# A change to a kernel

A Trainium2 kernel in raw Bass. Each change is traced through the code before it is run; then its result is given, and at the end why.

## The inputs

From the reference program:

~~~python
D_MODEL = 1024
BATCH = 1
SEQ = 256
DEPTH = 2
DEC_BATCH = 8
DEC_SEQ = 1
PAST_LEN = 1024
PAGE_SIZE = 128
N_A_LAYERS = DEPTH // 2
N_B_LAYERS = DEPTH - N_A_LAYERS
CHUNK = 128
GATE_WIDTH = 2 * D_MODEL
N_GATE_GROUPS = 8
GROUP_WIDTH = GATE_WIDTH // N_GATE_GROUPS
HEAD_DIM = 128
N_HEADS = D_MODEL // HEAD_DIM
ROT_DIM = HEAD_DIM // 4
ROPE_THETA = 500000.0
MOBA_BLOCK = 256
MOBA_TOPK = 3
Q_BLOCK = 64
N_EXPERT_GROUPS = 4
EXPERTS_PER_GROUP = 4
N_EXPERTS = N_EXPERT_GROUPS * EXPERTS_PER_GROUP
EXPERT_TOPK = 2
EXPERT_FF = D_MODEL // 2
EPS = 1e-6
kernel_name = 'hybrid_gmlp_moba_hmoe_step'
~~~

The reference program's inputs, by name, type and shape:

~~~text
x_prompt: float32 [1, 256, 1024]
x_sample: float32 [8, 1, 1024]
cache_k: float32 [80, 128, 8, 128]
cache_v: float32 [80, 128, 8, 128]
page_table: int32 [8, 8]
a_norm_g: float32 [1, 1024]
a_w_in: float32 [1, 1024, 4096]
a_ln_g: float32 [1, 2048]
a_ln_b: float32 [1, 2048]
a_w_s: float32 [1, 8, 128, 128]
a_b_s: float32 [1, 8, 128]
a_w_out: float32 [1, 2048, 1024]
kv_norm_g: float32 [1024]
w_kv: float32 [1024, 2048]
k_norm_g: float32 [128]
b_norm_g: float32 [1, 1024]
b_w_q: float32 [1, 1024, 1024]
q_norm_g: float32 [1, 128]
b_w_o: float32 [1, 1024, 1024]
moe_norm_g: float32 [2, 1024]
moe_w_rg: float32 [2, 1024, 4]
moe_b_rg: float32 [2, 4]
moe_w_re: float32 [2, 1024, 16]
moe_b_re: float32 [2, 16]
moe_w_gate: float32 [2, 16, 1024, 512]
moe_w_up: float32 [2, 16, 1024, 512]
moe_w_down: float32 [2, 16, 512, 1024]
~~~

## The kernel

This version passes the check below. Parts that the changes do not touch are left out, as marked.

~~~python
from contextlib import ExitStack
import concourse.bass as bass
from concourse import mybir
F32, I32 = mybir.dt.float32, mybir.dt.int32
ACT, ALU, AX = mybir.ActivationFunctionType, mybir.AluOpType, mybir.AxisListType
P = 128
D = 1024
KT = D // P
NP_TOK, NS = 256, 8
T = NP_TOK + NS
TILES = [(0, P), (P, P), (2 * P, NS)]
GW = 2 * D
CT = GW // P
# ... lines 14 to 21 stand in the diff
NPAGE, PAGE, NBLK = 8, 128, 4
CAP = 64
LIMIT = CAP
EPS = 1e-6
# ... lines 26 to 32 stand in the diff
    at, off = {}, 0
    for name, n in [("ident", P), ("ones", P), ("earlier", P), ("causal", 3 * P), ("iota", CAP), ("rot", ROT),
                    ("cos", T), ("sin", T), ("pick", 2 * NBLK), ("first", EPG), ("blk", NBLK), ("valid", 3)]:
# ... lines 36 to 38 left out
def constants():
# ... lines 40 to 53 left out
    half = ROT // 2
# ... lines 55 to 73 left out
class Chain:
    def __init__(self, eng, sem):
        self.eng, self.sem, self.base, self.n = eng, sem, 0, 0
    def ran(self, ins):
        self.n += 1
        return ins.then_inc(self.sem, 1)
    def wait(self):
        self.eng.wait_ge(self.sem, self.base + self.n)
    def link(self, ins):
        self.ran(ins)
        self.wait()
def wait_for(eng, sem, n):
    if not isinstance(n, int) or n > 0:
        eng.wait_ge(sem, n)
def bc(ap, shape):
    return ap.to_broadcast(list(shape))
def program(nc, a, o):
    ctx = ExitStack()
    with ctx:
        def sb(name, shape, dt=F32):
            return ctx.enter_context(nc.sbuf_tensor(name, list(shape), dt))
        def sem(name):
            return ctx.enter_context(nc.semaphore(name))
        W = sb("ring", [P, 8, SLOT])
        xT = sb("xT", [P, KT, T])
        CL, CN = const_layout()
        C = sb("consts", [P, CN])
        def const(name):
            off, n = CL[name]
            return C[:, off:off + n]
        ident, ones, earlier = const("ident"), const("ones"), const("earlier")
        gains = sb("gains", [P, 5, KT])
        G_A, G_M, G_KV, G_B = 0, 1, 3, 4
        hgain = sb("hgain", [P, 2])
# ... lines 108 to 112 left out
        rms, rstd = roots[:, 0, :], roots[:, 1, :]
# ... lines 114 to 118 left out
        def region(off, *shape):
            n = 1
            for s in shape:
                n *= s
            assert off + n <= ARENA, (off, n)
            v = A[:, off:off + n]
            if len(shape) == 1:
                return v
            names = "abc"[:len(shape)]
            return v.rearrange(f"p ({' '.join(names)}) -> p {' '.join(names)}", **dict(zip(names, shape)))
# ... lines 129 to 172 left out
        sgD = region(2112, T)
        heD = region(2376, FT, T)
        gb = region(3432, 3, P)
# ... lines 176 to 182 stand in the diff
        rmh = region(15120, T)
        rsh = region(15384, T)
        turned = region(11520, T)
        vTh = region(14592, 2, T)
        vTs = region(15384, H, NS)
        own = region(15448, H, NS)
# ... lines 189 to 205 stand in the diff
        V_BANKS = (0, 1, 3, 7, 4, 5, 6)
        def turn_bank(k):
            return PB[2 if k == 0 else V_BANKS[k - 1]]
# ... lines 209 to 215 left out
            return PB[j % 4]
        def y_bank(i, j):
# ... lines 218 to 231 stand in the diff
            for s in range(first, first + slots):
                filled[s] += each * times
        def expert_stages(l):
# ... lines 235 to 238 left out
            stage(f"up{l}", UP[l], times=NPAIR - 1)
            stage(f"down{l}", DOWN[l], times=NPAIR - 1)
        stage("v", 0, 4)
# ... lines 242 to 249 stand in the diff
            stage(f"V{s}", V_SLOT[s], each=64)
        stage("w_o", W_O)
        expert_stages(1)
        full = [sem(f"full{s}") for s in range(8)]
        def arrived(eng, name, slot, nth=1, each=16):
            eng.wait_ge(full[slot], before[name][slot] + each * nth)
        c_load, g_load, page_load = sem("c_load"), sem("g_load"), sem("page_load")
        x_load = [sem(f"x_load{t}") for t in range(3)]
        ss0_set, ss0_made, ss0_by_dve, rms0_made = (sem(n) for n in ["ss0_set", "ss0_made", "ss0_by_dve", "rms0_made"])
        xn_made, xn_turned, v_first = sem("xn_made"), sem("xn_turned"), sem("v_first")
        hx_by_dve, hx_by_act = sem("hx_by_dve"), sem("hx_by_act")
        ga_load, ws_load = sem("ga_load"), sem("ws_load")
        eps_set, wr_made, ws_masked = sem("eps_set"), sem("wr_made"), sem("ws_masked")
        ws_turned, ws_kept = sem("ws_turned"), sem("ws_kept")
        x_turned, x_kept = sem("x_turned"), sem("x_kept")
        sq_made, ss_out, rms_made, rstd_made, h_made = (sem(n) for n in
# ... lines 266 to 271 left out
        vec, v_rows_out, vec_own = sem("vector_steps"), sem("v_rows_out"), sem("own_weights_made")
        stored, y_stored = sem("stored"), sem("y_stored")
# ... lines 274 to 276 left out
        lgT_out, lgT_made, lg_out, hr_out, hr_kept = (sem(n) for n in ["lgT_out", "lgT_made", "lg_out", "hr_out", "hr_kept"])
        gates_made = sem("gates_made")
        soft_in, soft_out, chose_made, rank_out, many_set, moe_done = (sem(n) for n in [
            "soft_in", "soft_out", "chose_made", "rank_out", "many_set", "moe_done"])
        gate_out, up_out, down_out = (pair_of(n) for n in ["gate_out", "up_out", "down_out"])
# ... lines 282 to 288 left out
        vecD = pair_of("vector_steps_all")
        kq_out, kq_sq, kq_ss, kq_rms, kq_normed, kq_rot, kq_made = (sem(n) for n in [
# ... lines 291 to 297 stand in the diff
            sem(n) for n in ["qb_out", "s_made", "gs_out", "pm_made", "pm_turned", "dg_made", "mb_out",
                             "sc_made", "se_made", "rs_made", "den_out"])
        pv_out, ov_made, o_out, att_made = sem("pv_out"), sem("ov_made"), sem("o_out"), sem("att_made")
        wo_out, wo_added = sem("wo_out"), sem("wo_added")
        y_turned, yr_made, yr_late = sem("y_turned"), sem("yr_made"), sem("yr_late")
        block = ctx.enter_context(nc.Block())
        def w_rows(ap, k):
            return ap.rearrange("(p k) n -> p k n", k=k)
        def slot(s, k):
            return W[:, s, :].rearrange("p (k n) -> p k n", k=k)
        @block.sync
        def _(sp):
            for t in range(2):
                sp.dma_start(xr[:, t, :], a["x_prompt"][0, t * P:(t + 1) * P, :]).then_inc(x_load[t], 16)
# ... lines 312 to 324 left out
            def experts(layer):
# ... lines 326 to 349 left out
                def load_pair(i, gate_slot):
                    sp.wait_ge(gate_out[layer], i - 1)
                    load(i, gate_slot, gate, KT)
                    sp.wait_ge(up_out[layer], i)
                    load(i, UP[layer], up, KT)
                    sp.wait_ge(down_out[layer], i)
# ... lines 356 to 359 left out
            sp.wait_ge(u_out, CT)
            experts(0)
            def load_square(w, first):
                for q in range(2):
# ... lines 364 to 374 stand in the diff
                    page = sp.value_load(pages[0:1, s * NPAGE + g:s * NPAGE + g + 1],
                                         min_val=0, max_val=pool.shape[0] - 1)
# ... lines 377 to 392 stand in the diff
                sp.wait_ge(yr_made, t + 1)
                sp.wait_ge(yr_late, t + 1)
                dst = o["y_prompt"][0, t0:t0 + n, :] if t < 2 else o["y_sample"].rearrange("b s d -> (b s) d")
# ... lines 396 to 402 stand in the diff
            pool.dma_start(C[:, 2 * P:CN], a["consts"][:, 2 * P:CN]).then_inc(g_load, 16)
            pool.dma_start(wsr, a["a_w_s"][0].rearrange("g t s -> t g s")).then_inc(ws_load, 16)
            pool.dma_start(bs.rearrange("p g t -> p (g t)"), a["a_b_s"].rearrange("a g t -> a (g t)").partition_broadcast(P))\
                .then_inc(g_load, 16)
            for i, g in ((G_M, a["moe_norm_g"][0]), (G_M + 1, a["moe_norm_g"][1]), (G_KV, a["kv_norm_g"]),
                         (G_B, a["b_norm_g"][0])):
                pool.dma_start(gains[:, i, :], g.rearrange("(p k) -> p k", k=KT)).then_inc(g_load, 16)
            pool.dma_start(hgain[:, 0:1], a["k_norm_g"].rearrange("(p k) -> p k", k=1)).then_inc(g_load, 16)
            pool.dma_start(hgain[:, 1:2], a["q_norm_g"][0].rearrange("(p k) -> p k", k=1)).then_inc(g_load, 16)
# ... lines 412 to 437 left out
            def moe(l):
# ... lines 439 to 445 left out
                with pool.Else():
# ... lines 447 to 459 left out
                    with pool.Fori(1, NPAIR // 2) as q:
                        weigh(q, 0)
# ... lines 462 to 479 stand in the diff
            act.dma_start(C[:, 0:2 * P], a["consts"][:, 0:2 * P]).then_inc(c_load, 16)
            act.dma_start(gains[:, G_A, :], a["a_norm_g"][0].rearrange("(p k) -> p k", k=KT)).then_inc(ga_load, 16)
# ... lines 482 to 484 left out
            def square_and_root(n, sq, ready, base):
                load_table(ACT.Sqrt)
                for k in range(KT):
                    act.wait_ge(ready, base + k + 1)
                    nc.scalar.activation(sq[:, k, :], xT[:, k, :], ACT.Square).then_inc(sq_made, 1)
# ... lines 490 to 495 left out
            for t, n in ((0, P), (2, NS)):
# ... lines 497 to 504 left out
                lo, hi = (0, 1) if t == 0 else (1, 3)
# ... lines 506 to 522 left out
            def moe(l):
                load_table(ACT.Exp)
                for i in range(6):
                    half, t = divmod(i, 3)
# ... lines 527 to 552 left out
                with act.Else():
                    def pair(i, next_four):
# ... lines 555 to 561 left out
                        act.wait_ge(down_out[l], i + 1)
                        nc.scalar.activation(*rows_of(0), ACT.Copy).then_inc(dr_lo[l], 1)
# ... lines 564 to 567 left out
                    pair(NPAIR - 1, None)
                act.nop()
            act.wait_ge(stored, 32)
# ... lines 571 to 595 stand in the diff
                    nc.scalar.activation(p3[:, lo:lo + n], s3[:, lo:lo + n], ACT.Exp, bias=mx3[:, q:q + 1],
                                         scale=SCALE, accum_out=rs3[:, q:q + 1]).then_inc(ps_exp, 1)
            def keep_pT(h):
                act.wait_ge(pT_out, h + 1)
                if h:
                    act.wait_ge(po_out, h)
                nc.scalar.activation(pT3, PB[1][:, 0:3 * P], ACT.Copy).then_inc(pT_made, 1)
# ... lines 603 to 616 stand in the diff
                                     PB[2][:, 0:2 * P].rearrange("p (t d) -> p t d", t=2), ACT.Copy)\
                    .then_inc(v_rows_kept, 1)
# ... lines 619 to 652 stand in the diff
            act.wait_ge(y_turned, 2)
            for t, (_, n) in enumerate(TILES):
                nc.scalar.activation(y_half(t, n, 1), PB[3 + t][0:n, :].rearrange("q (k p) -> q k p", k=4), ACT.Copy)\
                    .then_inc(yr_late, 1)
        @block.tensor
        def _(pe):
            mm, tr = nc.tensor.matmul, nc.tensor.transpose
# ... lines 660 to 793 left out
            def moe(l, h_before):
# ... lines 795 to 804 left out
                def rows(i):
                    half, t = divmod(i, 3)
                    t0, n = TILES[t]
                    if i >= 4:
                        pe.wait_ge(hr_kept, 6 * l + i - 3)
                    for q in range(4):
                        if t == 0:
                            pe.wait_ge(h_made, h_before + 4 * half + q + 1)
                        last = tr(PB[4 + i % 4][0:n, q * P:(q + 1) * P], hT[:, 4 * half + q, t0:t0 + n], ident)
                    last.then_inc(hr_out, 1)
# ... lines 815 to 884 left out
                with pe.Else():
# ... lines 886 to 901 left out
                    def pair(i, odd, nth):
# ... lines 903 to 906 left out
                        own = CAP * 2 * odd
# ... lines 908 to 946 left out
                        last.then_inc(down_out[l], 1)
# ... lines 948 to 956 left out
                    else:
                        turn_y(KT - 2)
# ... lines 959 to 976 stand in the diff
                    last = mm(v_acc(h)[:, 0:T], slot(W_V + k // 4, 4)[:, k % 4, h * HD:(h + 1) * HD], hk[:, k, :],
                              start=(k == 0), stop=(k == KT - 1))
                last.then_inc(vp_out, 1)
            for g in range(2 * H + 3):
# ... lines 981 to 1023 stand in the diff
                    pe.wait_ge(v_rows_kept, 2 * h)
                for t, (t0, n) in enumerate(TILES):
                    last = tr(PB[2][0:n, t * P:(t + 1) * P], vTh[:, h % 2, t0:t0 + n], ident)
                last.then_inc(v_rows_out, 1)
            def prompt_logits(h):
                if h == 0:
                    pe.wait_ge(vp_kept, 2 * H)
                else:
                    pe.wait_ge(ps_max, h)
# ... lines 1033 to 1039 stand in the diff
                    last = tr(PB[1][:, b * P:(b + 1) * P], p3[:, b * P:(b + 1) * P], ident)
                last.then_inc(pT_out, 1)
            def prompt_values(h):
# ... lines 1043 to 1045 left out
                else:
                    pe.wait_ge(v_rows_kept, 2 * H)
                mm(PB[2][:, 0:2 * P], vrows[:, 0, h * HD:(h + 1) * HD], pT3[:, 0:2 * P], start=True, stop=False)
# ... lines 1049 to 1127 stand in the diff
            for j in range(KT):
                if j >= 2:
                    pe.wait_ge(wo_added, j - 1)
# ... lines 1131 to 1142 left out
        def _(dve):
            v = nc.vector
            steps = Chain(dve, vec)
            link, ran, settle = steps.link, steps.ran, steps.wait
# ... lines 1147 to 1169 left out
            def normed(n, targets):
                dve.wait_ge(rms_made, n + 1)
                v.reciprocal(rstd[:, :], rms[:, :]).then_inc(rstd_made, 1)
                dve.wait_ge(rstd_made, n + 1)
                for dst, g in targets:
                    for k in range(KT):
                        v.scalar_tensor_tensor(out=dst[:, k, :], in0=xT[:, k, :], scalar=gains[:, g, k:k + 1],
                                               in1=rstd[:, :], op0=ALU.mult, op1=ALU.mult).then_inc(h_made, 1)
# ... lines 1178 to 1238 left out
            def moe(l):
# ... lines 1240 to 1335 left out
                with dve.Else():
# ... lines 1337 to 1341 left out
                    def pair(q, second, first=False, last=False):
# ... lines 1343 to 1355 left out
                        dve.wait_ge(down_out[l], i + 1)
# ... lines 1357 to 1365 left out
                dve.nop()
            clear_rows()
# ... lines 1368 to 1397 stand in the diff
                if g == 0:
                    dve.wait_ge(qb_out, 2 * s + half + 1)
                if g % 4 == 0 and half == 0:
                    arrived(dve, f"K{s}", k_slot, each=64)
                for i in range(4):
                    h = 4 * half + i
                    kb = W[:, k_slot, (g % 4) * D + h * HD:(g % 4) * D + (h + 1) * HD]
                    last = v.tensor_tensor_reduce(kb, kb, PB[6 + half][:, i * P:(i + 1) * P], 1.0, 0.0,
# ... lines 1406 to 1412 stand in the diff
                    dve.wait_ge(ps_out, h + 1)
                    if h:
# ... lines 1415 to 1420 left out
                    v.tensor_scalar(mx3, mx3, -SCALE, None, ALU.mult).then_inc(ps_max, 1)
                def blocks():
                    dve.wait_ge(gs_out, s)
# ... lines 1424 to 1430 left out
                    for g in range(2):
                        half = scp.rearrange("p (b g) h -> p b g h", g=2)[:, :, g, :]
                        ran(v.scalar_tensor_tensor(out=half, in0=drop, scalar=NEG, in1=half, op0=ALU.mult, op1=ALU.add))
                    settle()
                    v.tensor_reduce(pmx, scp.rearrange("p g h -> p h g"), AX.X, ALU.max).then_inc(pm_made, 1)
                def maxima():
                    dve.wait_ge(pm_turned, s)
                    link(v.tensor_reduce(hm[0:H, :], PB[5][0:H, 128:256], AX.X, ALU.max))
                    v.tensor_scalar(dg[0:H, :], ident[0:H, 0:H], hm[0:H, 0:1], None, ALU.mult).then_inc(dg_made, 1)
                def shift():
                    dve.wait_ge(mb_out, s)
                    mine = own[:, :, s - 1]
                    link(v.tensor_tensor(mall, PB[3][:, 256:264], mine, ALU.max))
                    ran(v.tensor_tensor(sc[:, c, NPAGE, :], mine, mall, ALU.subtract))
                    ran(v.tensor_tensor(scp, scp, bc(mall.unsqueeze(1), [P, NPAGE, H]), ALU.subtract))
                    settle()
# ... lines 1447 to 1457 stand in the diff
                        .then_inc(rs_made, 1)
                def denominators():
                    dve.wait_ge(den_out, s)
# ... lines 1461 to 1483 stand in the diff
            link(v.tensor_tensor(own_w, own_w, vTs, ALU.mult))
            v.tensor_tensor(aT[:, :, NP_TOK:T], aT[:, :, NP_TOK:T], own_w, ALU.add).then_inc(att_made, 1)
            for j in range(KT):
                dve.wait_ge(wo_out, j + 1)
                v.tensor_tensor(xT[:, j, :], xT[:, j, :], PB[j % 2][:, 0:T], ALU.add).then_inc(wo_added, 1)
# ... lines 1489 to 1513 left out
~~~

## The check

Each version is built for the chip and then run in the instruction-level simulator with its race detector on. The run must end, and the outputs must be finite and agree with the reference within bounds. A version can fail by a data race, a semaphore race, a deadlock, NaN or inf, wrong values, a read of memory that it has not written, or a refusal by the build. The simulator fills memory that was never written with NaN and refuses most reads of bytes that still belong to an earlier tile. The race detector takes semaphore waits and drains, with what follows from them, as order. Queue order serves between TensorE's matmuls and transposes, except in the row-tile case below; on another engine it does not order a compute instruction's write after an earlier compute instruction's read, whatever the distance. It also counts as data races, when nothing orders them, two engines on one PSUM bank and 32-partition quadrant, reads included; two matmuls from different row tiles of one tiling mode into one bank and quadrant; and two Pool instructions in which different Q7 cores both read or both write the same 16 partitions, the cores being counted from each operand's start partition. A wait on an engine's compute instruction covers its earlier compute instructions. Most reads of SBUF or PSUM bytes last written under another tensor's name are refused, padding included.

## Change 1, to the kernel above

~~~diff
--- before.py
+++ after.py
@@ -14,8 +14,8 @@
 NG = 8
 H, HD = 8, 128
 ROT = HD // 4
-V_HEADS = [tuple(range(H))] + [()] * NS
-PROMPT_HEADS = [(), (0,), (1,), (2,), (3,), (4,), (5,), (6, 7), ()]
+V_STEPS = (1, 2, 3)
+PROMPT_HEADS = [(), (), (), (), (0, 1), (2, 3), (4, 5), (6, 7), ()]
 NE, NPAIR, EF = 16, 8, 512
 FT = EF // P
 NGRP, EPG = 4, 4
@@ -26,7 +26,7 @@
 SCALE = HD ** -0.5
 NEG = -1e30
 MIX_AFTER = [6, 7, 9, 10, 12, 13, 14, 15]
-ROWS_AT = [3, 4, 5, 6, 9, 10, 11, 12]
+ROWS_LATER = 11
 SMALL_LOADS = 16
 SLOT = 4096
 def const_layout():
@@ -176,7 +176,7 @@
         gcol = region(3816, T)
         hk, hq = region(0, KT, T), region(2112, KT, T)
         kq = region(4224, 2 * H, T)
-        krows = region(8448, 3, D)
+        krows = region(8448, 3, 4 * HD)
         vrows = region(11520, 3, D)
         sqB = region(8448, KT, T)
         sqh = region(14592, 2, T)
@@ -189,17 +189,17 @@
         ownp = region(15512, H, NS)
         own_w = region(15576, H, NS)
         aT = region(2112, H, T)
-        s3 = region(8448, 3 * P)
-        p3 = region(8832, 3 * P)
-        pT3 = region(9216, 3 * P)
-        mx3, rs3, ri3 = region(9600, 2), region(9602, 2), region(9604, 2)
-        sc = region(9608, 2, NPAGE + 1, H)
-        pe4 = region(9752, 2, NPAGE + 1, 32)
-        ov = region(10328, 512)
-        gsum, eqb, drop = region(10840, NBLK, H), region(10872, NBLK, H), region(10904, NBLK, H)
-        mnb, vmb, pmx, mall, rsum, den, rden, tmp8 = (region(10936 + 8 * i, H) for i in range(8))
-        dg = region(11000, H)
-        hm = region(11008, 1)
+        s3 = region(0, 3 * P)
+        p3 = region(384, 3 * P)
+        pT3 = region(768, 3 * P)
+        sc = region(9984, 2, NPAGE + 1, H)
+        pe4 = region(10128, 2, NPAGE + 1, 32)
+        ov = region(10704, 512)
+        gsum, eqb, drop = region(11216, NBLK, H), region(11248, NBLK, H), region(11280, NBLK, H)
+        mnb, vmb, pmx, mall, rsum, den, rden, tmp8 = (region(11312 + 8 * i, H) for i in range(8))
+        dg = region(11376, H)
+        hm = region(11384, 1)
+        mx3, rs3, ri3 = region(11386, 2), region(11388, 2), region(11390, 2)
         yr = region(2112, 3, D)
         PB = [ctx.enter_context(nc.psum_tensor(f"bank{i}", [P, 512], F32)) for i in range(8)]
         V_FIRST = 7
@@ -218,14 +218,18 @@
             last_pair = isinstance(i, int) and i == NPAIR - 1
             return PB[(6, 7)[j % 2] if last_pair else (6, 7, 0, 1)[j % 4]]
         def acc(g):
-            return PB[(0, 1, 7)[g % 3]]
+            return PB[(0, 1, 3)[g % 3]]
+        def kq_of(g):
+            return (H + g) % (2 * H)
+        def k_rows_out():
+            return PB[4][:, 0:2 * P], PB[4][0:NS, 2 * P:3 * P]
         def v_acc(h):
             return PB[(h + 1) % 2]
-        GATE0, UP0, DOWN0 = (4, 0), (6, 2), (0, 6)
-        GATE_ODD, GATE_EVEN, UP, DOWN = (2, 4), (0, 6), (4, 0), (6, 2)
-        W_K, W_Q, W_V, W_O = 0, 2, 4, 4
-        K_SLOT = [6, 2, 4, 2, 4, 2, 4, 2]
-        V_SLOT = [0, 6, 0, 6, 0, 6, 0, 6]
+        GATE0, UP0, DOWN0 = (4, 2), (6, 0), (0, 6)
+        GATE_ODD, GATE_EVEN, UP, DOWN = (2, 4), (0, 6), (4, 2), (6, 0)
+        W_Q, W_K, W_V, W_O = 0, 2, 6, 4
+        K_SLOT = [4, 0, 4, 0, 4, 0, 4, 0]
+        V_SLOT = [2, 2, 2, 6, 2, 6, 2, 6]
         filled, before = [0] * 8, {}
         def stage(name, first, slots=2, each=16, times=1):
             before[name] = list(filled)
@@ -242,8 +246,8 @@
         stage("u", 4, 4)
         stage("wout", 0, 4)
         expert_stages(0)
+        stage("w_q", W_Q)
         stage("w_k", W_K)
-        stage("w_q", W_Q)
         stage("w_v", W_V)
         for s in range(NS):
             stage(f"K{s}", K_SLOT[s], each=64)
@@ -291,7 +295,7 @@
             "kq_out", "kq_sq", "kq_ss", "kq_rms", "kq_normed", "kq_rot", "kq_made"])
         vp_out, vp_kept, rows_out, rows_kept, v_rows_kept = (
             sem(n) for n in ["vp_out", "vp_kept", "rows_out", "rows_kept", "v_rows_kept"])
-        own_in, own_out, own_made, k_stored, pad_set = (sem(n) for n in ["own_in", "own_out", "own_made", "k_stored", "pad_set"])
+        own_in, own_out, ps_sums, k_stored, pad_set = (sem(n) for n in ["own_in", "own_out", "ps_sums", "k_stored", "pad_set"])
         ps_out, ps_max, ps_exp, ps_norm, pT_out, pT_made, po_out, po_kept = (sem(n) for n in [
             "ps_out", "ps_max", "ps_exp", "ps_norm", "pT_out", "pT_made", "po_out", "po_kept"])
         qb_out, s_made, gs_out, pm_made, pm_turned, dg_made, mb_out, sc_made, se_made, rs_made, den_out = (
@@ -364,11 +368,9 @@
                     sp.dma_start(slot(first + q, 4), w[:, 4 * q:4 * q + 4, :]).then_inc(full[first + q], 16)
             w_kv = w_rows(a["w_kv"], KT)
             sp.wait_ge(gate_out[0], NPAIR - 1)
+            load_square(w_rows(a["b_w_q"][0], KT), W_Q)
+            sp.wait_ge(gate_out[0], NPAIR)
             load_square(w_kv[:, :, 0:D], W_K)
-            sp.wait_ge(gate_out[0], NPAIR)
-            load_square(w_rows(a["b_w_q"][0], KT), W_Q)
-            sp.wait_ge(up_out[0], NPAIR)
-            load_square(w_kv[:, :, D:2 * D], W_V)
             sp.wait_ge(page_load, 16)
             def load_pages(pool, s, first):
                 for g in range(NPAGE):
@@ -377,16 +379,21 @@
                     sp.dma_start(W[:, first + g // 4, (g % 4) * D:(g % 4 + 1) * D],
                                  pool[bass.ds(page, 1)].rearrange("a p h d -> (a p) (h d)"))\
                         .then_inc(full[first + g // 4], 16)
-            keys_free = [(down_out[0], NPAIR), (kq_out, 2 * H), (vp_out, H)] + [(s_made, 2 * (s - 1)) for s in range(3, NS)]
-            values_free = [(kq_out, H), (s_made, 2)] + [(pv_out, s - 1) for s in range(2, NS)]
+            sp.wait_ge(up_out[0], NPAIR)
+            load_pages(a["cache_k"], 0, K_SLOT[0])
+            sp.wait_ge(down_out[0], NPAIR)
+            load_square(w_kv[:, :, D:2 * D], W_V)
+            keys_free = [None, (kq_out, H)] + [(s_made, 2 * (s - 1)) for s in range(2, NS)]
+            values_free = [(kq_out, 2 * H), (pv_out, 1), (pv_out, 2), (vp_out, H)] + [(pv_out, s - 1) for s in range(4, NS)]
             for s in range(NS):
-                sp.wait_ge(*keys_free[s])
-                load_pages(a["cache_k"], s, K_SLOT[s])
+                if s + 1 < NS:
+                    sp.wait_ge(*keys_free[s + 1])
+                    load_pages(a["cache_k"], s + 1, K_SLOT[s + 1])
+                else:
+                    sp.wait_ge(s_made, 2 * (NS - 1))
+                    load_square(a["b_w_o"][0].rearrange("(h p) n -> p h n", p=P), W_O)
                 sp.wait_ge(*values_free[s])
                 load_pages(a["cache_v"], s, V_SLOT[s])
-            sp.wait_ge(s_made, 2 * (NS - 1))
-            w_o = a["b_w_o"][0].rearrange("(h p) n -> p h n", p=P)
-            load_square(w_o, W_O)
             sp.wait_ge(pv_out, NS - 1)
             experts(1)
             for t, (t0, n) in enumerate(TILES):
@@ -396,7 +403,7 @@
                 sp.dma_start(dst, yr[0:n, t, :]).then_inc(y_stored, 16)
             sp.wait_ge(y_stored, 16 * 3)
             sp.wait_ge(stored, 16 * 4)
-            sp.wait_ge(k_stored, 16 * 2)
+            sp.wait_ge(k_stored, 16 * 4)
         @block.gpsimd
         def _(pool):
             arrived(pool, "v", 0)
@@ -462,18 +469,18 @@
                         weigh(q, 1)
                 pool.nop()
             moe(0)
-            nc.gpsimd.wait_ge(rows_kept, 6)
-            for rows, kname in ((krows, "k"), (vrows, "v")):
-                if kname == "v":
-                    pool.wait_ge(v_rows_kept, 2 * H)
-                s_ = k_stored if kname == "k" else stored
-                pool.dma_start(o[kname + "_prompt"][0].rearrange("(t p) h d -> p t (h d)", p=P),
-                               rows[:, 0:2, :]).then_inc(s_, 16)
-                pool.dma_start(o[kname + "_sample"].rearrange("b s h d -> (b s) (h d)"),
-                               rows[0:NS, 2, :]).then_inc(s_, 16)
-                if kname == "k":
-                    pool.wait_ge(k_stored, 32)
-                    nc.gpsimd.memset(pe4, 0.0).then_inc(pad_set, 1)
+            pool.wait_ge(rms_made, 2)
+            nc.gpsimd.memset(pe4, 0.0).then_inc(pad_set, 1)
+            k_prompt = o["k_prompt"][0].rearrange("(t p) h d -> p t (h d)", p=P)
+            k_sample = o["k_sample"].rearrange("b s h d -> (b s) (h d)")
+            for half in range(2):
+                pool.wait_ge(rows_kept, H * (half + 1))
+                mine = slice(4 * HD * half, 4 * HD * (half + 1))
+                pool.dma_start(k_prompt[:, :, mine], krows[:, 0:2, :]).then_inc(k_stored, 16)
+                pool.dma_start(k_sample[:, mine], krows[0:NS, 2, :]).then_inc(k_stored, 16)
+            pool.wait_ge(v_rows_kept, 2 * H)
+            pool.dma_start(o["v_prompt"][0].rearrange("(t p) h d -> p t (h d)", p=P), vrows[:, 0:2, :]).then_inc(stored, 16)
+            pool.dma_start(o["v_sample"].rearrange("b s h d -> (b s) (h d)"), vrows[0:NS, 2, :]).then_inc(stored, 16)
             moe(1)
         @block.scalar
         def _(act):
@@ -571,25 +578,39 @@
             square_and_root(0, sqB, a_added, 0)
             moe(0)
             square_and_root(1, sqB, moe_done, 0)
-            def rows_copy(g, rows):
-                for t, (_, n) in enumerate(TILES):
-                    act.wait_ge(rows_out, g + 1)
-                    nc.scalar.activation(rows[0:n, t, 512 * (g % 2):512 * (g % 2 + 1)], PB[4 + t][0:n, :], ACT.Copy)\
-                        .then_inc(rows_kept, 1)
-            for g in range(2 * H + 1):
+            def keep_k_rows(r):
+                act.wait_ge(rows_out, r + 1)
+                if r == 4:
+                    act.wait_ge(k_stored, 32)
+                prompt, sample = k_rows_out()
+                mine = slice((r % 4) * HD, (r % 4 + 1) * HD)
+                nc.scalar.activation(krows[:, 0:2, mine], prompt.rearrange("p (t d) -> p t d", t=2), ACT.Copy)\
+                    .then_inc(rows_kept, 1)
+                nc.scalar.activation(krows[0:NS, 2, mine], sample, ACT.Copy).then_inc(rows_kept, 1)
+            def keep_v(h):
+                if h == 0:
+                    act.wait_ge(kq_normed, 2 * H)
+                act.wait_ge(vp_out, h + 1)
+                if h >= 2:
+                    act.wait_ge(v_rows_out, h - 1)
+                nc.scalar.activation(vTh[:, h % 2, :], v_acc(h)[:, 0:T], ACT.Copy).then_inc(vp_kept, 1)
+                nc.scalar.activation(vTs[:, h, :], v_acc(h)[:, NP_TOK:T], ACT.Copy).then_inc(vp_kept, 1)
+            for g in range(2 * H + 3):
                 if g < 2 * H:
                     act.wait_ge(kq_out, g + 1)
                     if g >= 2:
                         act.wait_ge(kq_ss, g - 1)
                     nc.scalar.activation(sqh[:, g % 2, :], acc(g)[:, 0:T], ACT.Square).then_inc(kq_sq, 1)
-                if g >= 1:
+                if 1 <= g <= 2 * H:
                     act.wait_ge(kq_ss, g)
                     if g >= 2:
                         act.wait_ge(kq_normed, g - 1)
                     nc.scalar.activation(rmh, PB[2][:, 0:T], ACT.Sqrt, bias=eps[:, 0:1], scale=1.0 / HD)\
                         .then_inc(kq_rms, 1)
-                if g - 1 in (ROWS_AT[3], ROWS_AT[7]):
-                    rows_copy(ROWS_AT.index(g - 1) // 4, krows)
+                if g >= ROWS_LATER:
+                    keep_k_rows(g - ROWS_LATER)
+                if g > 2 * H:
+                    keep_v(g - 2 * H - 1)
             def exp_prompt(h):
                 act.wait_ge(ps_max, h + 1)
                 for q, (lo, n) in enumerate(((0, P), (P, 2 * P))):
@@ -603,14 +624,11 @@
             def keep_po(h):
                 act.wait_ge(po_out, h + 1)
                 nc.scalar.activation(aT[:, h, 0:NP_TOK], PB[2][:, 0:NP_TOK], ACT.Copy).then_inc(po_kept, 1)
-            def keep_v(h):
-                if h == 0:
-                    act.wait_ge(kq_normed, 2 * H)
-                act.wait_ge(vp_out, h + 1)
-                if h >= 2:
-                    act.wait_ge(v_rows_out, h - 1)
-                nc.scalar.activation(vTh[:, h % 2, :], v_acc(h)[:, 0:T], ACT.Copy).then_inc(vp_kept, 1)
-                nc.scalar.activation(vTs[:, h, :], v_acc(h)[:, NP_TOK:T], ACT.Copy).then_inc(vp_kept, 1)
+            def scale_prompt(h):
+                act.wait_ge(ps_sums, h + 1)
+                for q, (lo, n) in enumerate(((0, P), (P, 2 * P))):
+                    nc.scalar.activation(p3[:, lo:lo + n], p3[:, lo:lo + n], ACT.Copy, scale=ri3[:, q:q + 1])\
+                        .then_inc(ps_norm, 1)
             def keep_v_rows(h):
                 act.wait_ge(v_rows_out, h + 1)
                 nc.scalar.activation(vrows[:, 0:2, h * HD:(h + 1) * HD],
@@ -619,34 +637,39 @@
                 nc.scalar.activation(vrows[0:NS, 2, h * HD:(h + 1) * HD], PB[2][0:NS, 2 * P:3 * P], ACT.Copy)\
                     .then_inc(v_rows_kept, 1)
             act.wait_ge(pad_set, 1)
-            for s in range(NS + 1):
+            for s in range(1, NS + 1):
                 prompt = PROMPT_HEADS[s]
+                c = (s - 1) % 2
+                if s == V_STEPS[-1] + 1:
+                    keep_v_rows(H - 1)
                 if prompt:
                     exp_prompt(prompt[0])
-                if s >= 1:
-                    c = (s - 1) % 2
-                    act.wait_ge(sc_made, s)
-                    nc.scalar.activation(pe4[:, c, :, 0:H], sc[:, c, :, :], ACT.Exp, scale=SCALE).then_inc(se_made, 1)
+                act.wait_ge(sc_made, s)
+                nc.scalar.activation(pe4[:, c, :, 0:H], sc[:, c, :, :], ACT.Exp, scale=SCALE).then_inc(se_made, 1)
+                if s in V_STEPS:
+                    keep_v_rows(2 * s - 2)
+                    keep_v(2 * s)
                 if prompt:
+                    scale_prompt(prompt[0])
                     keep_pT(prompt[0])
                 for h in prompt[1:]:
                     exp_prompt(h)
-                if s >= 1:
-                    act.wait_ge(pv_out, s)
-                    if s >= 2:
-                        act.wait_ge(o_out, s - 1)
-                    nc.scalar.activation(ov, PB[4][:, :], ACT.Copy).then_inc(ov_made, 1)
+                act.wait_ge(pv_out, s)
+                if s >= 2:
+                    act.wait_ge(o_out, s - 1)
+                nc.scalar.activation(ov, PB[4][:, :], ACT.Copy).then_inc(ov_made, 1)
+                if s in V_STEPS:
+                    keep_v_rows(2 * s - 1)
+                    keep_v(2 * s + 1)
+                    if s == V_STEPS[-1]:
+                        keep_v_rows(H - 2)
                 if prompt:
                     keep_po(prompt[0])
                 for h in prompt[1:]:
+                    scale_prompt(h)
                     keep_pT(h)
                     keep_po(h)
-                for h in V_HEADS[s]:
-                    keep_v(h)
-                    if h:
-                        keep_v_rows(h - 1)
-                    if h == H - 1:
-                        keep_v_rows(h)
+            act.wait_ge(k_stored, 64)
             act.wait_ge(stored, 64)
             square_and_root(2, sqM, wo_added, 0)
             moe(1)
@@ -959,18 +982,24 @@
                         turn_y(KT - 1)
                 pe.nop()
             moe(0, 0)
-            def rows(g, src):
-                if g % 4 == 0 and g:
-                    pe.wait_ge(rows_kept, 3 * (g // 4))
+            def k_rows(r):
+                pe.wait_ge(kq_made, H + r + 1)
+                if r:
+                    pe.wait_ge(rows_kept, 2 * r)
+                prompt, sample = k_rows_out()
                 for t, (t0, n) in enumerate(TILES):
-                    last = tr(PB[4 + t][0:n, (g % 4) * P:(g % 4 + 1) * P], src[:, t0:t0 + n], ident)
-                if g % 4 == 3:
-                    last.then_inc(rows_out, 1)
+                    last = tr(prompt[:, t * P:(t + 1) * P] if t < 2 else sample, kq[:, r, t0:t0 + n], ident)
+                last.then_inc(rows_out, 1)
+            def queries(s, half):
+                for h in range(4):
+                    last = mm(PB[6 + half][:, h * P:(h + 1) * P],
+                              bc(kq[:, H + 4 * half + h, NP_TOK + s:NP_TOK + s + 1], [P, P]), ident, start=True, stop=True)
+                last.then_inc(qb_out, 1)
             def project_v(h):
                 if h >= 2:
                     pe.wait_ge(vp_kept, 2 * (h - 1))
                 else:
-                    pe.wait_ge(kq_normed, 2 * H - 2 + h)
+                    pe.wait_ge(kq_normed, 2 * H - 2 + 2 * h)
                 for k in range(KT):
                     if h == 0 and k % 4 == 0:
                         arrived(pe, "w_v", W_V + k // 4)
@@ -981,43 +1010,41 @@
                 if g < 2 * H:
                     if g >= 3:
                         pe.wait_ge(kq_normed, g - 2)
+                    w_slot, name, h = (W_Q, "w_q", hq) if g < H else (W_K, "w_k", hk)
                     for k in range(KT):
                         if g % H == 0:
                             pe.wait_ge(h_made, (2 if g else 1) * KT + k + 1)
-                        if g < H:
-                            if g == 0 and k % 4 == 0:
-                                arrived(pe, "w_k", W_K + k // 4)
-                            w, h = slot(W_K + k // 4, 4)[:, k % 4, g * HD:(g + 1) * HD], hk
-                        else:
-                            if g == H and k % 4 == 0:
-                                arrived(pe, "w_q", W_Q + k // 4)
-                            w, h = slot(W_Q + k // 4, 4)[:, k % 4, (g - H) * HD:(g - H + 1) * HD], hq
-                        last = mm(acc(g)[:, 0:T], w, h[:, k, :], start=(k == 0), stop=(k == KT - 1))
+                            if k % 4 == 0:
+                                arrived(pe, name, w_slot + k // 4)
+                        last = mm(acc(g)[:, 0:T], slot(w_slot + k // 4, 4)[:, k % 4, (g % H) * HD:(g % H + 1) * HD],
+                                  h[:, k, :], start=(k == 0), stop=(k == KT - 1))
                     last.then_inc(kq_out, 1)
                 if 1 <= g <= 2 * H:
                     pe.wait_ge(kq_sq, g)
                     if g >= 2:
                         pe.wait_ge(kq_rms, g - 1)
                     mm(PB[2][:, 0:T], ones, sqh[:, (g - 1) % 2, :], start=True, stop=True).then_inc(kq_ss, 1)
-                if g == 2 * H:
-                    project_v(0)
+                if g in (2 * H, 2 * H + 1):
+                    project_v(g - 2 * H)
                 if 2 <= g < 2 * H + 2:
                     pe.wait_ge(kq_normed, g - 1)
                     if g >= 3:
                         pe.wait_ge(kq_made, g - 2)
-                    mm(PB[3][0:ROT, 0:T], const("rot"), kq[:, g - 2, :], start=True, stop=True).then_inc(kq_rot, 1)
-                if g in ROWS_AT:
-                    r = ROWS_AT.index(g)
-                    pe.wait_ge(kq_made, r + 1)
-                    rows(r, kq[:, r, :])
-            project_v(1)
-            pe.wait_ge(kq_normed, 2 * H)
-            pe.wait_ge(rows_kept, 6)
-            def queries(s, half):
-                for h in range(4):
-                    last = mm(PB[6 + half][:, h * P:(h + 1) * P],
-                              bc(kq[:, H + 4 * half + h, NP_TOK + s:NP_TOK + s + 1], [P, P]), ident, start=True, stop=True)
-                last.then_inc(qb_out, 1)
+                    mm(PB[5][0:ROT, P:P + T], const("rot"), kq[:, kq_of(g - 2), :], start=True, stop=True).then_inc(kq_rot, 1)
+                if g == H - 1:
+                    pe.wait_ge(kq_made, 4)
+                    queries(0, 0)
+                elif g == H + 2:
+                    pe.wait_ge(kq_made, H)
+                    queries(0, 1)
+                elif g == H + 6:
+                    pe.wait_ge(s_made, 1)
+                    queries(1, 0)
+                if g >= ROWS_LATER:
+                    k_rows(g - ROWS_LATER)
+            pe.wait_ge(own_in, 1)
+            mm(PB[3][:, 0:H * NS], ones, ownp.rearrange("p h s -> p (h s)"), start=True, stop=True).then_inc(own_out, 1)
+            pe.wait_ge(rows_kept, 2 * H)
             def turn_v_head(h):
                 pe.wait_ge(vp_kept, 2 * h + 1)
                 if h:
@@ -1033,7 +1060,7 @@
                 mm(PB[0][:, 0:P], kq[:, H + h, 0:P], kq[:, h, 0:P], start=True, stop=True)
                 mm(PB[0][:, P:3 * P], kq[:, H + h, P:2 * P], kq[:, h, 0:2 * P], start=True, stop=True).then_inc(ps_out, 1)
             def prompt_turn(h):
-                pe.wait_ge(ps_norm, h + 1)
+                pe.wait_ge(ps_norm, 2 * (h + 1))
                 if h:
                     pe.wait_ge(pT_made, h)
                 for b in range(3):
@@ -1049,79 +1076,65 @@
                 mm(PB[2][:, P:2 * P], vrows[:, 1, h * HD:(h + 1) * HD], pT3[:, 2 * P:3 * P], start=False, stop=True)\
                     .then_inc(po_out, 1)
             def open_step(s):
-                if s >= 1:
-                    pe.wait_ge(s_made, 2 * s)
-                    if s >= 2:
-                        pe.wait_ge(att_made, s - 1)
-                    else:
-                        pe.wait_ge(own_made, 1)
-                    mm(PB[3][:, 64:128], ones, sc[:, (s - 1) % 2, 0:NPAGE, :].rearrange("p g h -> p (g h)"),
-                       start=True, stop=True).then_inc(gs_out, 1)
+                pe.wait_ge(s_made, 2 * s)
+                mm(PB[3][:, 64:128], ones, sc[:, (s - 1) % 2, 0:NPAGE, :].rearrange("p g h -> p (g h)"),
+                   start=True, stop=True).then_inc(gs_out, 1)
                 if s < NS:
                     queries(s, 1)
-            def next_queries(s):
-                if s + 1 < NS:
-                    pe.wait_ge(s_made, 2 * s + 1)
-                    queries(s + 1, 0)
-            pe.wait_ge(kq_made, 2 * H)
-            queries(0, 0)
-            open_step(0)
-            pe.wait_ge(own_in, 1)
-            mm(PB[3][:, 0:H * NS], ones, ownp.rearrange("p h s -> p (h s)"), start=True, stop=True).then_inc(own_out, 1)
-            for s in range(NS + 1):
+            open_step(1)
+            for s in range(1, NS + 1):
                 c = (s - 1) % 2
                 prompt = PROMPT_HEADS[s]
+                if s == V_STEPS[-1] + 1:
+                    turn_v_head(H - 1)
                 if prompt:
                     prompt_logits(prompt[0])
-                if s >= 1:
-                    pe.wait_ge(pm_made, s)
-                    tr(PB[5][0:H, 128:256], pmx, ident).then_inc(pm_turned, 1)
-                    pe.wait_ge(dg_made, s)
-                    mm(PB[3][:, 256:264], ones[0:H, :], dg[0:H, :], start=True, stop=True).then_inc(mb_out, 1)
+                pe.wait_ge(pm_made, s)
+                tr(PB[5][0:H, 128:256], pmx, ident).then_inc(pm_turned, 1)
+                pe.wait_ge(dg_made, s)
+                mm(PB[3][:, 256:264], ones[0:H, :], dg[0:H, :], start=True, stop=True).then_inc(mb_out, 1)
+                if s in V_STEPS:
+                    project_v(2 * s)
+                    turn_v_head(2 * s - 2)
                 if prompt:
                     prompt_turn(prompt[0])
                 for h in prompt[1:]:
                     prompt_logits(h)
-                if s >= 1:
-                    pe.wait_ge(rs_made, s)
-                    mm(PB[5][:, 264:272], ones, rsum, start=True, stop=True).then_inc(den_out, 1)
-                    v_slot = V_SLOT[s - 1]
-                    if s >= 2:
-                        pe.wait_ge(ov_made, s - 1)
-                    for g in range(NPAGE):
-                        if g % 4 == 0:
-                            arrived(pe, f"V{s - 1}", v_slot + g // 4, each=64)
-                        for half in range(2):
-                            q = 2 * (g % 2) + half
-                            last = mm(PB[4][32 * q:32 * q + 32, :], pe4[:, c, g, :],
-                                      W[:, v_slot + g // 4, (g % 4) * D + 512 * half:(g % 4) * D + 512 * (half + 1)],
-                                      start=(g < 2), stop=(g >= NPAGE - 2), tile_position=(0, 32 * q))
-                    last.then_inc(pv_out, 1)
+                pe.wait_ge(rs_made, s)
+                mm(PB[5][:, 264:272], ones, rsum, start=True, stop=True).then_inc(den_out, 1)
+                v_slot = V_SLOT[s - 1]
+                if s >= 2:
+                    pe.wait_ge(ov_made, s - 1)
+                for g in range(NPAGE):
+                    if g % 4 == 0:
+                        arrived(pe, f"V{s - 1}", v_slot + g // 4, each=64)
+                    for half in range(2):
+                        q = 2 * (g % 2) + half
+                        last = mm(PB[4][32 * q:32 * q + 32, :], pe4[:, c, g, :],
+                                  W[:, v_slot + g // 4, (g % 4) * D + 512 * half:(g % 4) * D + 512 * (half + 1)],
+                                  start=(g < 2), stop=(g >= NPAGE - 2), tile_position=(0, 32 * q))
+                last.then_inc(pv_out, 1)
                 if prompt:
                     prompt_values(prompt[0])
-                if s >= 1:
-                    pe.wait_ge(ov_made, s)
-                    for b in range(4):
-                        last = mm(PB[3][:, 272 + b:272 + b + 5:4], ov[:, b * P:(b + 1) * P],
-                                  const("pick").rearrange("p (b n) -> p b n", n=2)[:, b, :], start=True, stop=True)
-                    last.then_inc(o_out, 1)
-                for h in V_HEADS[s]:
-                    if h >= 2:
-                        project_v(h)
-                    if h:
-                        turn_v_head(h - 1)
-                    if h == 3:
-                        next_queries(s)
-                    elif h == 5:
-                        open_step(s + 1)
-                    elif h == H - 1:
-                        turn_v_head(h)
-                if not V_HEADS[s]:
-                    next_queries(s)
+                pe.wait_ge(ov_made, s)
+                if s >= 2:
+                    pe.wait_ge(att_made, s - 1)
+                for b in range(4):
+                    last = mm(PB[3][:, 272 + b:272 + b + 5:4], ov[:, b * P:(b + 1) * P],
+                              const("pick").rearrange("p (b n) -> p b n", n=2)[:, b, :], start=True, stop=True)
+                last.then_inc(o_out, 1)
+                if s in V_STEPS:
+                    project_v(2 * s + 1)
+                    turn_v_head(2 * s - 1)
+                    if s == V_STEPS[-1]:
+                        turn_v_head(H - 2)
+                if s + 1 < NS:
+                    pe.wait_ge(s_made, 2 * s + 1)
+                    queries(s + 1, 0)
                 for h in prompt[1:]:
                     prompt_turn(h)
                     prompt_values(h)
-                if not V_HEADS[s] and s < NS:
+                if s < NS:
                     open_step(s + 1)
             pe.wait_ge(att_made, NS + 1)
             pe.wait_ge(po_kept, H)
@@ -1368,30 +1381,7 @@
             normed(0, [])
             moe(0)
             dve.wait_ge(moe_done, KT)
-            normed(1, [(hk, G_KV)])
-            for g in range(2 * H + 2):
-                if g < 2 * H:
-                    dve.wait_ge(kq_rms, g + 1)
-                    link(v.reciprocal(rsh, rmh))
-                    v.scalar_tensor_tensor(out=kq[:, g, :], in0=acc(g)[:, 0:T], scalar=hgain[:, g // H:g // H + 1],
-                                           in1=rsh, op0=ALU.mult, op1=ALU.mult).then_inc(kq_normed, 1)
-                    dve.wait_ge(kq_normed, g + 1)
-                if g < KT // 2:
-                    for k in (2 * g, 2 * g + 1):
-                        v.scalar_tensor_tensor(out=hq[:, k, :], in0=xT[:, k, :], scalar=gains[:, G_B, k:k + 1],
-                                               in1=rstd[:, :], op0=ALU.mult, op1=ALU.mult).then_inc(h_made, 1)
-                if g >= 1 and g <= 2 * H:
-                    dve.wait_ge(kq_rot, g)
-                    rot = kq[0:ROT, g - 1, :]
-                    ran(v.tensor_tensor(turned[0:ROT, :], PB[3][0:ROT, 0:T], const("sin")[0:ROT, :], ALU.mult))
-                    link(v.tensor_tensor(rot, rot, const("cos")[0:ROT, :], ALU.mult))
-                    v.tensor_tensor(rot, rot, turned[0:ROT, :], ALU.add).then_inc(kq_made, 1)
-                    dve.wait_ge(kq_made, g)
-            v.tensor_tensor(ownp, kq[:, 0:H, NP_TOK:T], kq[:, H:2 * H, NP_TOK:T], ALU.mult).then_inc(own_in, 1)
-            dve.wait_ge(own_out, 1)
-            v.tensor_copy(own.rearrange("p h s -> p (h s)"), PB[3][:, 0:H * NS]).then_inc(own_made, 1)
-            dve.wait_ge(own_made, 1)
-            dve.wait_ge(pad_set, 1)
+            normed(1, [(hq, G_B)])
             def keys(s, half, g):
                 c = s % 2
                 k_slot = K_SLOT[s] + g // 4
@@ -1406,7 +1396,32 @@
                                                   ALU.mult, ALU.add, sc[:, c, g, h:h + 1])
                 if g == NPAGE - 1:
                     last.then_inc(s_made, 1)
-            for s in range(NS + 1):
+            for g in range(2 * H + 1):
+                if g < 2 * H:
+                    dve.wait_ge(kq_rms, g + 1)
+                    link(v.reciprocal(rsh, rmh))
+                    v.scalar_tensor_tensor(out=kq[:, kq_of(g), :], in0=acc(g)[:, 0:T], scalar=hgain[:, 1 - g // H:2 - g // H],
+                                           in1=rsh, op0=ALU.mult, op1=ALU.mult).then_inc(kq_normed, 1)
+                    dve.wait_ge(kq_normed, g + 1)
+                if g < KT // 2:
+                    for k in (2 * g, 2 * g + 1):
+                        v.scalar_tensor_tensor(out=hk[:, k, :], in0=xT[:, k, :], scalar=gains[:, G_KV, k:k + 1],
+                                               in1=rstd[:, :], op0=ALU.mult, op1=ALU.mult).then_inc(h_made, 1)
+                if g >= 1:
+                    dve.wait_ge(kq_rot, g)
+                    rot = kq[0:ROT, kq_of(g - 1), :]
+                    ran(v.tensor_tensor(turned[0:ROT, :], PB[5][0:ROT, P:P + T], const("sin")[0:ROT, :], ALU.mult))
+                    link(v.tensor_tensor(rot, rot, const("cos")[0:ROT, :], ALU.mult))
+                    v.tensor_tensor(rot, rot, turned[0:ROT, :], ALU.add).then_inc(kq_made, 1)
+                    dve.wait_ge(kq_made, g)
+                if H <= g < 2 * H:
+                    for n in (2 * (g - H), 2 * (g - H) + 1):
+                        keys(0, n // NPAGE, n % NPAGE)
+            v.tensor_tensor(ownp, kq[:, 0:H, NP_TOK:T], kq[:, H:2 * H, NP_TOK:T], ALU.mult).then_inc(own_in, 1)
+            def keep_own():
+                dve.wait_ge(own_out, 1)
+                link(v.tensor_copy(own.rearrange("p h s -> p (h s)"), PB[3][:, 0:H * NS]))
+            for s in range(1, NS + 1):
                 c = (s - 1) % 2
                 scp = sc[:, c, 0:NPAGE, :]
                 def prompt_max(h):
@@ -1447,11 +1462,7 @@
                     v.sem_inc(sc_made, 1)
                 def prompt_norm(h):
                     dve.wait_ge(ps_exp, 2 * (h + 1))
-                    link(v.reciprocal(ri3, rs3))
-                    ran(v.tensor_scalar(p3[:, 0:P], p3[:, 0:P], ri3[:, 0:1], None, ALU.mult))
-                    ran(v.tensor_scalar(p3[:, P:3 * P], p3[:, P:3 * P], ri3[:, 1:2], None, ALU.mult))
-                    settle()
-                    v.sem_inc(ps_norm, 1)
+                    v.reciprocal(ri3, rs3).then_inc(ps_sums, 1)
                 def row_sums():
                     dve.wait_ge(se_made, s)
                     v.tensor_reduce(rsum, pe4[:, c, 0:NPAGE, 0:H].rearrange("p g h -> p h g"), AX.X, ALU.add)\
@@ -1461,23 +1472,27 @@
                     link(v.tensor_tensor(den, PB[5][:, 264:272], pe4[:, c, NPAGE, 0:H], ALU.add))
                     link(v.reciprocal(rden, den))
                     v.tensor_tensor(own_w[:, :, s - 1], rden, pe4[:, c, NPAGE, 0:H], ALU.mult).then_inc(vec_own, 1)
-                def result():
+                def result(s):
                     dve.wait_ge(o_out, s)
                     v.tensor_tensor(aT[:, :, NP_TOK + s - 1], rden, PB[3][:, 272:280], ALU.mult).then_inc(att_made, 1)
-                after = {(0, 0): blocks, (0, 2): maxima, (0, 4): shift, (0, 6): row_sums, (1, 0): denominators,
-                         (1, 6): result}
+                after = {(0, 0): blocks, (0, 2): maxima, (0, 4): shift, (0, 6): row_sums, (1, 2): denominators}
                 prompt_after = {(0, 1): (prompt_max, 0), (0, 5): (prompt_norm, 0),
                                 (1, 2): (prompt_max, 1), (1, 5): (prompt_norm, 1)}
                 for half in range(2):
                     for g in range(NPAGE):
                         if s < NS:
                             keys(s, half, g)
-                        if s >= 1 and (half, g) in after:
+                        if (half, g) == (0, 0) and s == 1:
+                            keep_own()
+                        if (half, g) == (0, 1) and s >= 2:
+                            result(s - 1)
+                        if (half, g) in after:
                             after[half, g]()
                         if (half, g) in prompt_after:
                             part, nth = prompt_after[half, g]
                             for h in PROMPT_HEADS[s][nth:nth + 1]:
                                 part(h)
+            result(NS)
             dve.wait_ge(att_made, NS)
             dve.wait_ge(vec_own, NS)
             dve.wait_ge(vp_kept, 2 * H)
~~~

### Trace

1. The diff, hunk by hunk.
- `V_STEPS`, `PROMPT_HEADS`, `ROWS_LATER`: values in steps 1 to 3, prompt heads in steps 4 to 7.
- Regions: `krows` is halved; `s3`, `p3`, `pT3` move to 0; `sc`, `pe4`, `ov` and the small ones move to 9984 and up.
- Banks: `acc` uses 0, 1, 3; key rows use bank 4; rotation uses bank 5.
- Ring slots, stage order and the SP loads change.
- `own_made` gives way to `ps_sums`.
- Pool: `pe4` is cleared early; key rows are stored in halves (`k_stored` 64).
- ACT: `keep_k_rows`, `keep_v`, `scale_prompt`. PE: queries first, `keys(0)` inside the projection loop, waits changed in `open_step`.
- DVE: `keys(0)` moves into the loop; `keep_own` and `result(s - 1)` move into the step.

2. Regions. `krows` ends at 8448+1536=9984, `sc` at 10128, `pe4` at 10704, `ov` at 11216, `gsum`/`eqb`/`drop` at 11312, eight vectors at 11376, `dg` 11384, `hm` 11385, `ri3` 11392. `vrows` and `turned` start at 11520, so nothing collides. `sqB` spans 8448 to 10560 under `krows`, `sc`, `pe4`; the memset has `pool.wait_ge(rms_made, 2)`, and that root follows the sums PE took from `sqB`. `s3` lies on `hk`; it is first used at step 4 after `ps_out`, which PE issues behind `project_v(7)` of step 3, so that wait covers the readers.

3. Ring slots, layer 0. Pair 6's gate is in 0, pair 7's in 2, up in 4, down in 6. `gate_out` 7 frees 0 for w_q, `gate_out` 8 frees 2 for w_k, `up_out` 8 frees 4 for K0, `down_out` 8 frees 6 for w_v. K1 into 0 waits `kq_out` 8, V0 into 2 waits 16. V1 and V2 wait `pv_out` 1 and 2; V3 into 6 waits `vp_out` 8; V4 into 2 waits `pv_out` 3, when V2 has been read. V7 waits 6, V5 being read. K2 waits `s_made` 2, w_o waits 14, when K6 is finished. Per-slot stage order matches per-slot load order. Layer 1 swaps 0 and 2 everywhere, keeping roles: gate0 takes V6's slot, up0 K7's. The waits inside `experts` are left out.

4. Can the projection loop hang? PE g=7: `queries(0, 0)` needs `kq_made` 4, and rotations to index 5 are already issued. g=10 needs 8; rotation 7 was issued at g=9. g=14 needs `s_made` 1, set by DVE at g=11 (n=6, 7), which needs `kq_rms` 12 and `kq_rot` 11, both from PE g=12. `k_rows(g - 11)` needs `kq_made` g-2, whose rotation was issued at g-1. At r=4 ACT waits `k_stored` 32; Pool issues those stores at `rows_kept` 8, reached at r=3. The later two stores need `rows_kept` 16, which lies behind that ACT wait, so the count has one meaning. No cycle in these counts.

5. Indices. `kq_of(0..7)` is 8..15 with `hgain` column 1, the query gain; `kq_of(8..15)` is 0..7 with column 0. `h_made` 9..16 is `hq`, 17..24 is `hk`, agreeing with `(2 if g else 1) * KT + k + 1`. `project_v(0)` writes bank 1, last used by g=13: wait 14. `project_v(1)` writes bank 0, last used by g=15: wait 16. Both are exact.

6. Bank 4: PE waits `rows_kept` 2r before each row turn and 16 before the steps, so ACT's copies precede `pv`. Bank 5: DVE's last rotation read precedes `pm_made`, which the turn into `PB[5]` waits for. Banks 6 and 7 are rewritten behind `s_made` 1 and 2.

7. Bank 3, before step 1. PE runs, in order, `pe.wait_ge(own_in, 1)`, the sum into `PB[3][:, 0:H * NS]` incrementing `own_out`, `pe.wait_ge(rows_kept, 2 * H)`, then `open_step(1)`: `pe.wait_ge(s_made, 2 * s)` with value 2, then `mm(PB[3][:, 64:128], ones, sc...)` incrementing `gs_out`. DVE runs `own_in`, then in step 1 `keys(1, 0, 0)`, then `keep_own`: `dve.wait_ge(own_out, 1)` and `tensor_copy` from `PB[3][:, 0:H * NS]`. Question: what holds the second matmul until this copy has read? `s_made` 2 was set in DVE's g=15, before `own_in`. `rows_kept` 16 comes from ACT, whose `keep_k_rows(7)` depends on `rows_out` and `kq_made` 16, again before the copy. The copy's increment goes to the `vec` chain, on which PE waits nowhere here. Before the change `s_made` 2, then set after the copy, already held this pair apart, and the removed `pe.wait_ge(own_made, 1)` did so again; with `keys(0)` moved ahead of the copy, neither does.

8. Does the other direction order it? `blocks` waits `gs_out` 1, but in the body `keep_own()` is called ahead of `after[half, g]()`, so the copy is issued before that wait. `own_out` is an earlier matmul's increment and says nothing of the next. So a TensorE write to columns 64 to 127 and a VectorE read of columns 0 to 63, all quadrants of bank 3, stand unordered. The Trainium skill's PSUM page says a different address in the same bank and quadrant still collides. The values would survive in logic, since a start clears bits and not data; the failure is the conflict.

9. Is the same true of `result(s - 1)`? It reads `PB[3][:, 272:280]` at (0, 1), behind `blocks`, which already waited for `gs_out` s; the next PE write to bank 3 waits `dg_made` s, set after it. The later `o` matmul waits `att_made` s-1. That pair is ordered, which leaves only step 1 open.

10. Value path: `project_v(2)` into bank 1 waits `vp_kept` 2; `keep_v(3)` waits `v_rows_out` 2, issued right after `project_v(3)`. ACT's order `keep_v_rows(0)`, `keep_v(2)` follows PE's. Step 3 turns 4, 5, 6 and step 4 turns 7, matched on ACT. `scale_prompt` adds 2 per head and `prompt_turn` waits 2(h+1). `ri3` for the next head is rewritten only after its `ps_exp`, which ACT issues behind the earlier scaling. These agree.

11. Weighing: the deadlock, slot and region questions closed, the waits inside `experts` apart. One fault remains, present on every schedule because order is judged by waits: the gate-sum matmul of `open_step(1)` against `keep_own`'s read of bank 3. The forecast is a data race reported on that PSUM bank, early in the steps.

Verdict before the run: it fails with a data race (chance of passing: 4 in 100).

### Result

The version failed with a data race.

~~~text
PsumBankConflict: PSUM bank conflict (core 0): PE WRITE(bank3) and the earlier DVE READ(bank3) both use PSUM bank 3, partitions 0-31, and nothing orders them: the earlier instruction is DVE instruction #500 and engine PE is only synchronized with DVE instructions through #491.
Prior Instruction I-9038 : DVE TensorCopy wait:S[own_out]>=1 out=[dt.float32@arena_set+15448:[[15880, 128], [1, 64]]] in=[dt.float32@bank3_set:[[512, 128], [1, 64]]]  update:S[vector_steps]++1
Current Instruction I-5679 :  PE Matmult wait:S[s_made]>=2 out=[dt.float32@bank3_set+64:[[512, 128], [1, 64]]] in=[dt.float32@arena_set+9984:[[15880, 128], [1, 64]], dt.float32@consts_set+128:[[1411, 128], [1, 128]]] start_tensor_calc=True stop_tensor_calc=True tile_size=(128, 128) tile_position=(0, 0)  update:S[gs_out]++1
~~~

## Trying a fix

Steps 7 and 8 found it: the message's I-5679 is the gate-sum matmul at bank3+64, and I-9038, DVE #500, is the `keep_own` copy, while PE knows DVE only through #491. A repair must restore the dropped `own_made` signal ahead of `open_step(1)`.

~~~diff
--- before.py
+++ after.py
@@ -296,5 +296,6 @@
         vp_out, vp_kept, rows_out, rows_kept, v_rows_kept = (
             sem(n) for n in ["vp_out", "vp_kept", "rows_out", "rows_kept", "v_rows_kept"])
-        own_in, own_out, ps_sums, k_stored, pad_set = (sem(n) for n in ["own_in", "own_out", "ps_sums", "k_stored", "pad_set"])
+        own_in, own_out, own_made, ps_sums, k_stored, pad_set = (
+            sem(n) for n in ["own_in", "own_out", "own_made", "ps_sums", "k_stored", "pad_set"])
         ps_out, ps_max, ps_exp, ps_norm, pT_out, pT_made, po_out, po_kept = (sem(n) for n in [
             "ps_out", "ps_max", "ps_exp", "ps_norm", "pT_out", "pT_made", "po_out", "po_kept"])
@@ -1082,4 +1083,5 @@
                 if s < NS:
                     queries(s, 1)
+            pe.wait_ge(own_made, 1)
             open_step(1)
             for s in range(1, NS + 1):
@@ -1421,5 +1423,6 @@
             def keep_own():
                 dve.wait_ge(own_out, 1)
-                link(v.tensor_copy(own.rearrange("p h s -> p (h s)"), PB[3][:, 0:H * NS]))
+                v.tensor_copy(own.rearrange("p h s -> p (h s)"), PB[3][:, 0:H * NS]).then_inc(own_made, 1)
+                dve.wait_ge(own_made, 1)
             for s in range(1, NS + 1):
                 c = (s - 1) % 2
~~~

PE now issues the gate sum only after the copy has read bank 3. No cycle arises: before the copy DVE needs `qb_out` 3, K1 and `own_out`, all supplied ahead of the new wait, and `blocks` waits for `gs_out` only afterwards. DVE's own wait keeps the order that `link` gave. The cost is one more semaphore. Later bank 3 pairs are covered by `gs_out`, `dg_made` and `att_made`; a hidden fault in left-out lines is the main remaining risk. Chance of passing: 86 in 100.

The patched version passed the check.

The pass confirms that a wait between the copy and the gate sum cures the fault; no chip ran it. "must restore the dropped `own_made` signal" is too strong: a second `own_in` increment on the copy, awaited by PE and DVE, could order the pair as well. The list of waits for the later bank 3 pairs is not complete: for one, the read of `PB[3][:, 256:264]` in `shift` comes before the `o` matmul by `rs_made`, which PE awaits ahead of the value matmuls. Given up is an overlap: the gate sum and `queries(1, 1)` now wait until `keys(1, 0, 0)` and the copy are done. The rest of change 1 stays.

## Why change 1 failed

The deciding rule is the check's: two engines on one PSUM bank and quadrant need an order, reads included, whichever columns they touch. By the Trainium skill's PSUM page a chip would be harmed too whenever the two overlap in time: `PSUM_COLLISION`, and the colliding reader mostly gets wrong data (not run).

The trace in hindsight. The forecast was right. Step 7 decided it by listing each PE wait ahead of `open_step(1)` and dating its increment; step 8 closed the reverse direction by the order of `keep_own()` and `blocks`.

Two side remarks are false and one is loose; none bears on the verdict. Step 1 lists `keys(0)` under PE, but it is DVE code; what PE gains in the projection loop is `queries` and `project_v(1)`. Step 10 says that ACT's order `keep_v_rows(0)`, `keep_v(2)` follows PE's, but PE issues `project_v(2)` before `turn_v_head(0)`. That reversal cannot hang, since these two wait only for `vp_kept` 2 and 1, which `keep_v(0)` sets earlier. Step 4 is loose in taking `kq_rms` 12 from PE: ACT's root sets it, after PE's `kq_ss` 12 of g=12. Recounted and in agreement: the region ends 9984 to 11392, project waits 14 and 16, `rows_kept` 8 and 16, `s_made` 1 at g=11.

Step 3 leaves the waits inside `experts` unread, as it says. The pass of the patched version, which leaves the regions, slots and value order of change 1 alone, shows them acceptable to the simulator.

To carry over. When a change removes a semaphore that kept two engines apart on a PSUM bank, take each access of the one engine to that bank and quadrant, and find the waits that order it before or after the other engine's accesses there, whichever columns they touch. A wait on an increment set before an access does not put that access first.
